# A change to a kernel

A Trainium2 kernel in Tile. Each change is traced through the code before it is run; then its result is given, and at the end why.

## The inputs

From the reference program:

~~~python
D_MODEL = 1024
BATCH = 1
SEQ = 256
DEPTH = 1
CHUNK = 64
Q_BLOCK = 128
MIX_WIDTH = D_MODEL
HG_WIDTH = MIX_WIDTH // 2
HG_HEADS = 4
HG_DK = HG_WIDTH // HG_HEADS
FOX_WIDTH = MIX_WIDTH - HG_WIDTH
FOX_HEADS = 8
FOX_DH = FOX_WIDTH // FOX_HEADS
IN_COLS = 4 * HG_WIDTH + 3 * FOX_WIDTH + FOX_HEADS
N_EXPERT_GROUPS = 4
EXPERTS_PER_GROUP = 4
N_EXPERTS = N_EXPERT_GROUPS * EXPERTS_PER_GROUP
TOP_K = 2
EXPERT_HIDDEN = D_MODEL // 2
NORM_EPS = 1e-6
NEG_INF = -1e30
DEPTH_2 = 2
RMS_EPS = 1e-6
D_FF = 2816
SSD_WIDTH = D_MODEL
SSD_HEADDIM = 64
SSD_HEADS = SSD_WIDTH // SSD_HEADDIM
SSD_GROUPS = 2
SSD_HPG = SSD_HEADS // SSD_GROUPS
SSD_STATE = 128
SSD_CONV = 5
SSD_CHUNK = 128
SSD_XBC = SSD_WIDTH + 2 * SSD_GROUPS * SSD_STATE
MLA_HEADS = 8
MLA_Q_LORA = D_MODEL // 4
MLA_KV_LORA = D_MODEL // 8
MLA_NOPE = 64
MLA_ROPE = 32
MLA_QK = MLA_NOPE + MLA_ROPE
MLA_V = 64
MLA_WIDTH = MLA_HEADS * MLA_V
ROPE_BASE = 10000.0
ATTN_BLOCK = 128
CONV_WIDTH = D_MODEL // 2
CONV_K = 3
def setup_inputs(seed=0):
    out = dict(first_inputs(seed))
    for name, value in second_inputs(seed + 1).items():
        if name != "x":
            out[name + "_2"] = value
    return out
def setup_inputs(seed=0):
    import zlib
    import numpy as np
    out = dict(_drawn_inputs(seed))
    spreads = {}
    factors = {'hg_norm': 2.831,
     'b_expert': 3.204,
     'mla_q_norm_2': 2.732,
     'mla_k_head_norm_2': 2.678,
     'b_group': 3.161}
    for name, (base, spread) in spreads.items():
        noise = np.random.default_rng([zlib.crc32(name.encode()), seed]).standard_normal(out[name].shape)
        drawn = base * np.exp(spread * noise) if base else spread * noise
        out[name] = __import__('jax').numpy.asarray(drawn.astype(out[name].dtype))
    for name, factor in factors.items():
        out[name] = (out[name] * factor).astype(out[name].dtype)
    return out
~~~

## The kernel

This version passes the check below. Parts that the changes do not touch are left out, as marked.

~~~python
import math
from contextlib import ExitStack
import numpy as np
import concourse.bacc as bacc
import concourse.bass as bass
import concourse.tile as tile
from concourse import bass_utils, mybir
F32 = mybir.dt.float32
F32R = mybir.dt.float32r
BF16 = mybir.dt.bfloat16
I32 = mybir.dt.int32
AF = mybir.ActivationFunctionType
OP = mybir.AluOpType
AX = mybir.AxisListType
PSUM = bass.MemoryType.PSUM
P = 128
T = 256
TB = 2
D = 1024
KT = 8
CH = 2048
EPS = 1e-6
DFF = 2816
NEG = -1e30
# ... lines 25 to 32 stand in the diff
    a = w[:, c0:c0 + n * P].reshape(k, P, n, P)
    return [np.ascontiguousarray(a[:, :, i].transpose(1, 0, 2)).reshape(P, k * P) for i in range(n)]
def _agroup(w, c0, n, kper):
    k = w.shape[0] // P
# ... lines 37 to 41 left out
def _pairs(bt):
    return [np.concatenate(bt[i:i + 2], axis=1) for i in range(0, len(bt), 2)]
# ... lines 44 to 46 left out
def _colstacked(parts):
    off, outs, pos = {}, [], 0
    for name, a in parts:
        off[name] = (pos, a.shape[1])
        outs.append(a)
        pos += a.shape[1]
    return off, np.ascontiguousarray(np.concatenate(outs, axis=1))
def layout(inp):
# ... lines 55 to 63 left out
    moe = []
# ... lines 65 to 67 left out
    out["wmoe"] = _stack(moe)
    for nm in ("ffn1", "ffn2"):
        for l in range(2):
            g, u, d = (f[f"{nm}_w_{s}_2"][l] for s in ("gate", "up", "down"))
# ... lines 72 to 74 left out
            for i in range(11):
                for j in (2 * i, 2 * i + 1):
                    ch.append(np.concatenate([gt[j], ut[j]], axis=1))
                ch.append(dn[i])
            out[f"{nm}_{l}"] = _stack(ch)
    for l in range(2):
# ... lines 81 to 87 left out
        wl = np.concatenate([w[:, 2592:2592 + 416], w[:, 2560:2592]], axis=1)
# ... lines 89 to 91 left out
        half = lambda a: _agroup(wo[a:a + 512], 0, 512, 4) + _agroup(wo[a:a + 512], 512, 512, 4)
        out[f"wout2_{l}"] = _stack(half(1536) + _agroup(wo[:1024], 0, 1024, 2) + half(1024))
# ... lines 94 to 122 left out
COL_SIZES = [("final", 8), ("attn_norm", 8), ("ffn_norm", 8), ("lb0", 4), ("lb1", 4), ("hg_norm", 1), ("fox_norm", 1),
             ("foxf", 64), ("wr", 160), ("fox_b", 1)]
# ... lines 125 to 131 left out
ROW_SIZES.append(("final", 1024))
def _offsets(sizes):
    off, pos = {}, 0
    for n, s in sizes:
        off[n] = (pos, s)
        pos += s
    return off, pos
COL_OFF, COL_N = _offsets(COL_SIZES)
ROW_OFF, ROW_N = _offsets(ROW_SIZES)
def constants():
# ... lines 142 to 152 left out
          ("inv", np.tile((10000.0 ** (-np.arange(16, dtype=np.float32) / np.float32(16))).astype(np.float32), (P, 1)))]
    c["cf"] = np.concatenate([a for _, a in fc], axis=1).astype(np.float32)
    lev = []
    for L in (1, 2, 4, 8, 16, 32, 64):
        s, t = i[:, None], i[None, :]
        lev.append(((s // (2 * L) == t // (2 * L)) & (s % (2 * L) < L) & (t % (2 * L) >= L)).astype(np.int32))
    c["lev"] = np.concatenate(lev, axis=1).astype(np.int32)
# ... lines 160 to 162 left out
class Weights:
    def __init__(self, sub):
        self.sub, self.hi, self.lo = sub, [], []
    def __call__(self, a, n):
        i, o = divmod(a, self.sub)
        return self.hi[i][:, o:o + n], self.lo[i][:, o:o + n]
class Kern:
    def __init__(self, tc, ctx, io):
        self.tc, self.nc, self.ctx, self.io = tc, tc.nc, ctx, io
# ... lines 172 to 176 left out
        self.wp = ep(name="wp", bufs=1)
        self.sm = ep(name="sm", bufs=3)
        self.ps = ep(name="ps", bufs=1, space=PSUM)
        self.X = [self.res.tile([P, D], F32, name=f"X{t}") for t in range(TB)]
        self.cf = self.const.tile([P, CF_N], F32, name="cf")
        self.colt = self.const.tile([P, COL_N], F32, name="colt")
        self.rowt = self.const.tile([P, ROW_N - D], F32, name="rowt")
        with tc.high_priority(offset=100000):
# ... lines 185 to 191 stand in the diff
    def half_X(self, h):
        s = slice(h * 512, (h + 1) * 512)
        for t in range(TB):
            self.nc.sync.dma_start(self.X[t][:, s], self.io["x"][t][:, s])
    def small_inputs(self):
        nc, rows = self.nc, self.io["rows"]
        nc.sync.dma_start(self.colt[:, 24:], self.io["cols"][:, 24:])
        nc.sync.dma_start(self.cf[:, P:], self.io["cf"][:, P:])
        nc.sync.dma_start(self.rowt, bass.AP(tensor=rows.tensor, offset=rows.offset, ap=[[0, P], [1, ROW_N - D]]))
# ... lines 201 to 203 left out
    def col(self, n, i=None):
        o, s = COL_OFF[n]
        return self.colt[:, o:o + s] if i is None else self.colt[:, o + i:o + i + 1]
    def row(self, n):
        o, m = ROW_OFF[n]
        return self.rowt[:, o:o + m]
    def bank(self, tag="wk", bufs=None):
        return self.ps.tile([P, 512], F32, name=tag, tag=tag, bufs=bufs or 4)
    def load(self, ap, n=CH, sub=1024, eng=None):
# ... lines 213 to 225 stand in the diff
                s = slice(a, a + sub)
                nc.scalar.copy(hi[:, :sub], raw[:, s])
# ... lines 228 to 245 stand in the diff
        nc.tensor.matmul(out, ah, bh, start=start, stop=False)
        nc.tensor.matmul(out, ah, bl, start=False, stop=False)
        nc.tensor.matmul(out, al, bh, start=False, stop=stop)
    def rsqrt(self, out, ss, scale, n, pool=True):
# ... lines 250 to 258 left out
    def newton(self, out, v, y, c):
        nc = self.nc
        nc.vector.tensor_scalar(c.bitcast(I32), v.bitcast(I32), 1, None, op0=OP.logical_shift_right)
        nc.vector.tensor_scalar(y.bitcast(I32), c.bitcast(I32), -1.0, float(0x5F3759DF), op0=OP.mult, op1=OP.add)
# ... lines 263 to 266 left out
    def urgent(self):
        return self.tc.high_priority(offset=URGENT)
    def add_to_X(self, t, n, ps, scale):
        x = self.X[t][:, n * 512:(n + 1) * 512]
# ... lines 271 to 275 left out
    def half_T(self, h):
        nc = self.nc
        for k in range(4 * h, 4 * h + 4, 2):
            ps = self.bank()
            for t in range(TB):
                for j in range(2):
                    nc.tensor.transpose(ps[:, j * T + t * P:j * T + (t + 1) * P],
                                        self.X[t][:, (k + j) * P:(k + j + 1) * P], self.ident)
            yield k, ps
    def half_parts(self, h):
        out = []
        for n in "hl":
            a = self.act.tile([P, 4, T], F32R, name=f"x{n}{h}", tag=f"x{n}{h}")
            out.append([a[:, i] for i in range(4)])
        return out
    def enter(self, h):
        gain = self.gains[0]
        if gain is None:
            return
        if h == 0:
            self.xT = ([], [])
        nc = self.nc
        xh, xl = self.xT
        hi, lo = self.half_parts(h)
        xh += hi
        xl += lo
        for k, ps in self.half_T(h):
            with self.urgent():
                for j in range(2):
                    g = self.fin[:, k + j:k + j + 1] if gain == "fin" else self.col(gain, k + j)
                    s = slice(j * T, (j + 1) * T)
# ... lines 307 to 309 left out
        if h == 1:
            self.gains.pop(0)
    def inv_rms(self, pool=True):
        nc = self.nc
        ss = self.sm.tile([P, 2, TB], F32, name="ss")
        inv = self.sm.tile([P, TB], F32, name="inv")
        for n in range(2):
            for t in range(TB):
                junk = self.act.tile([P, 512], BF16, name="junk")
                nc.scalar.activation(junk, self.X[t][:, n * 512:(n + 1) * 512], AF.Square, accum_out=ss[:, n, t:t + 1])
# ... lines 320 to 322 left out
    def bcast(self, inv, pool=None):
        nc = self.nc
        ps = self.bank("acc")
# ... lines 326 to 329 left out
        nc.scalar.copy(o, ps[:, :T])
        return o
    def ffn(self, w, final=False):
        with self.tc.tile_pool(name="ffn", bufs=1) as fp:
            self._ffn(fp, self.io[w], final)
    def final_norm(self, fp):
        nc, rows = self.nc, self.io["rows"]
        row = fp.tile([P, D], F32, name="final")
        nc.scalar.dma_start(row, bass.AP(tensor=rows.tensor, offset=rows.offset + ROW_OFF["final"][0],
                                         ap=[[0, P], [1, D]]))
        inv = self.inv_rms()
        for t in range(TB):
            nc.vector.scalar_tensor_tensor(self.X[t], self.X[t], inv[:, t:t + 1], row, op0=OP.mult, op1=OP.mult)
        inv1 = self.inv_rms()
        nc.vector.tensor_tensor(inv, inv, inv1, op=OP.mult)
        return inv
    def _ffn(self, fp, ap, final):
        nc = self.nc
# ... lines 348 to 354 stand in the diff
        self.enter(1)
        for part in range(2):
            self.projB(first[part][:, :T], w, part * 1024, xh, xl, 4, 8)
        inv = self.final_norm(fp) if final else self.inv_rms()
        def hidden(gate, up=None):
            gu = fp.tile([P, 2, T], F32, name="gu", bufs=2)
            if up is None:
                nc.vector.tensor_tensor(gu, gate.rearrange("p (a t) -> p a t", a=2),
                                        invb.unsqueeze(1).to_broadcast([P, 2, T]), op=OP.mult)
            else:
                nc.vector.tensor_tensor(gu[:, 0], gate[:, :T], invb, op=OP.mult)
                nc.vector.tensor_tensor(gu[:, 1], up[:, :T], invb, op=OP.mult)
# ... lines 367 to 372 left out
            nc.scalar.copy(hh, h)
            nc.vector.tensor_sub(hl, h, hh.bitcast(F32))
            return hh, hl
        def gate_up(j):
            w = self.load(ap[3 * (j // 2) + j % 2])
            ps = self.bank()
            for part in range(2):
                self.projB(ps[:, part * T:(part + 1) * T], w, part * 1024, xh, xl)
            return ps
        def down(i, hs, acc):
            w = self.load(ap[3 * i + 2])
            for n in range(2):
                for t in range(TB):
                    ts = slice(t * P, (t + 1) * P)
# ... lines 387 to 394 left out
        ahead = 4 if final else 2
        ps = [first] + [(gate_up(j),) for j in range(1, ahead)]
# ... lines 397 to 399 left out
        for j in range(2, 23):
            if ahead <= j < 22:
                hs.append(hidden(gate_up(j)))
            if j % 2 == 0:
                if acc is None:
                    acc = [[self.bank("acc") for _ in range(2)] for _ in range(TB)]
                down(j // 2 - 1, hs[:2], acc)
                hs = hs[2:]
# ... lines 408 to 413 stand in the diff
        for c in range(2):
            w = self.load(w_ap[c])
            for k in range(4):
                kk = c * 4 + k
                for t in range(TB):
                    ts = slice(t * P, (t + 1) * P)
                    self.mm3(ps[t], xh[kk][:, ts], xl[kk][:, ts], *w(k * 512, 512), kk == 0, kk == KT - 1)
                if k % 2 and between is not None:
                    between(c * 4 + k)
        return ps
    def _block1(self, mp):
        nc, io = self.nc, self.io
        win, wout = io["win"], io["wout"]
        lev = mp.tile([P, 7 * P], I32, name="lev")
        v = mp.tile([P, TB, 512], F32, name="hv")
        self.enter(0)
        xh, xl = self.xT
        def between(k):
            if k == 1:
                with self.tc.high_priority(offset=AHEAD):
# ... lines 434 to 436 left out
        self.fine = True
        ps = self.projA(win[4:6], xh, xl, "acc", between)
        self.fine = False
        with self.tc.high_priority(offset=AHEAD):
            self.small_inputs()
            nc.sync.dma_start(lev, io["lev"])
        self.setup()
        inv = self.inv_rms()
# ... lines 445 to 464 left out
        f = mp.tile([P, 4, T], F32, name="hf", tag="C", bufs=2)
# ... lines 466 to 486 left out
        H = dict(kT=kT, b=b, qT=qT, lev=lev, S=mp.tile([P, 4, TB, P], F32, name="S"),
# ... lines 488 to 495 left out
        logits, turn, values = self.fox_steps(mp, fq, fk, fv, cum, fo)
# ... lines 497 to 521 left out
        ps = self.projA(win[12:14], xh, xl, "acc", during_values)
# ... lines 523 to 525 left out
        ps = self.projA(win[6:8], xh, xl, "acc", during_gate)
        post = []
        gates = mp.tile([P, TB, 512], F32, name="hg", tag="fq")
# ... lines 529 to 535 left out
        self.slots = [s for h in range(2) for s in zip(*self.half_parts(h))]
# ... lines 537 to 547 left out
        self.head_norm(mp, o, 4, P, post=post)
# ... lines 549 to 567 left out
    def hgrn_levels(self, mp, H):
        C = self.hgrn_factors(mp, H, 0)
        yield
        self.hgrn_diag(H)
        for li in range(8):
            ahead = self.hgrn_factors(mp, H, li + 1) if li < 7 else None
            yield
            self.hgrn_scores(H, li, C)
            C = ahead
        yield
    def hgrn_factors(self, mp, H, li):
        nc = self.nc
        L = 128 >> li
        n = 512 // L
        view = lambda a: a.rearrange("p h (n two l) -> p (h n) two l", two=2, l=L)
        C = mp.tile([P, 4, T], F32, name="C", tag="C", bufs=2)
# ... lines 584 to 616 left out
        ps = self.bank()
# ... lines 618 to 646 left out
    def fox_steps(self, mp, fq, fk, fv, cum, o):
# ... lines 648 to 654 left out
        def logits(u):
# ... lines 656 to 659 left out
            for j, h in enumerate(hs):
# ... lines 661 to 666 left out
        def turn(u):
            p = st.pop(("p", u))
            ps = self.bank()
            for i in range(4):
                s = slice(i * P, (i + 1) * P)
                nc.tensor.transpose(ps[:, s], p[:, s], self.ident)
            pt = st["t", u] = self.t512(mp, "pt")
            self.evacuate(pt, ps, u % 2)
        def values(u):
            t, n, hs = heads(u)
            pt = st.pop(("t", u))
            ps = self.bank()
            nb = t + 1
            for j, h in enumerate(hs):
                for s in range(nb):
                    i = j * nb + s
                    nc.tensor.matmul(ps[:, j * 96:(j + 1) * 96], pt[:, i * P:(i + 1) * P],
                                     fv[:, s, h * 65:h * 65 + 96], start=s == 0, stop=s == nb - 1)
            pair = o[:, t].rearrange("p (a two) d -> p a two d", two=2)
            _, par, j0 = units[u]
            self.normalise_heads(mp, pair[:, j0:j0 + len(hs), par], ps, len(hs))
        return logits, turn, values
    def more_raw(self, n):
        self.morectx = self.tc.tile_pool(name="more", bufs=1)
        self.more, self.nmore = self.morectx.__enter__(), n
    def fewer_raw(self):
# ... lines 693 to 728 stand in the diff
        hi, lo = self.xtok[n]
        x = self.X[t][:, n * 512:(n + 1) * 512]
        last = n == 1 and t == 1
        def turn(n, t):
# ... lines 733 to 744 stand in the diff
        if n == 1 and t == 0:
            turn(0, 1)
            route(0, 0)
            route(0, 1)
        if last:
            turn(1, 0)
            route(1, 0)
            turn(1, 1)
            route(1, 1)
        with self.urgent():
            nc.scalar.copy(hi[:, t], x)
            if not last:
                nc.vector.tensor_tensor(lo[:, t], x, hi[:, t].bitcast(F32), op=OP.subtract)
        if last:
# ... lines 759 to 781 stand in the diff
        m = mp.tile([P, n, 1], F32, name=name + "m")
        nc.vector.tensor_reduce(m[:, :, 0], p, axis=AX.X, op=OP.max)
        sc = mp.tile([P, n, 4], F32, name=name + "s")
        nc.vector.tensor_tensor(sc, p, m.to_broadcast([P, n, 4]), op=OP.is_equal)
        nc.vector.tensor_tensor(sc, sc, self.cfs("w4").unsqueeze(1).to_broadcast([P, n, 4]), op=OP.mult)
        ms = mp.tile([P, n, 1], F32, name=name + "k")
        nc.vector.tensor_reduce(ms[:, :, 0], sc, axis=AX.X, op=OP.max)
        oh = mp.tile([P, n, 4], F32, name=name + "o")
        nc.vector.tensor_tensor(oh, sc, ms.to_broadcast([P, n, 4]), op=OP.is_equal)
        return m, oh
    def route(self, mp, inv):
        nc = self.nc
        lt = mp.tile([20, T], F32, name="Lt")
        for t in range(TB):
            nc.vector.tensor_copy(lt[:, t * P:(t + 1) * P], self.rps[t][:20, :P])
        ps = self.bank()
        L = mp.tile([P, TB, 5, 4], F32, name="L")
        for t in range(TB):
            nc.tensor.transpose(ps[:, 20 * t:20 * t + 20], lt[:, t * P:(t + 1) * P], self.ident[:20, :20])
        for t in range(TB):
            nc.vector.scalar_tensor_tensor(L[:, t].rearrange("p g e -> p (g e)"), ps[:, 20 * t:20 * t + 20], inv[:, t:t + 1],
                                           self.row("br"), op0=OP.mult, op1=OP.add)
        m1, o1 = self.first_max(mp, "p1", L.rearrange("p t g e -> p (t g) e"), TB * 5)
        m1, o1 = (a.rearrange("p (t g) e -> p t g e", t=TB) for a in (m1, o1))
        e2 = mp.tile([P, TB, 4, 4], F32, name="rp2")
        for t in range(TB):
            nc.vector.scalar_tensor_tensor(e2[:, t], o1[:, t, 1:5], NEG, L[:, t, 1:5], op0=OP.mult, op1=OP.add)
        m2, o2 = self.first_max(mp, "p2", e2.rearrange("p t g e -> p (t g) e"), TB * 4)
        m2, o2 = (a.rearrange("p (t g) e -> p t g e", t=TB) for a in (m2, o2))
        sel = mp.tile([P, TB, 4, 4], F32, name="rsel")
        selb = mp.tile([P, TB, 16], BF16, name="rselb")
        oh = o1[:, :, 0].unsqueeze(3).to_broadcast([P, TB, 4, 4])
        nc.vector.tensor_tensor(sel, o1[:, :, 1:5], o2, op=OP.add)
        nc.vector.tensor_tensor(sel, sel, oh, op=OP.mult)
        nc.vector.tensor_copy(selb, sel.rearrange("p t g e -> p t (g e)"))
        cn = self.bank()
        for t in range(TB):
            r = cn[:, 16 * t:16 * t + 16]
            if t:
                nc.tensor.matmul(r, self.onesb, selb[:, 0], start=True, stop=False)
            nc.tensor.matmul(r, self.exclb, selb[:, t], start=t == 0, stop=True)
        for t in range(TB):
            nc.tensor.matmul(cn[:, 32:48], self.onesb, selb[:, t], start=t == 0, stop=t == 1)
# ... lines 825 to 840 stand in the diff
        nc.scalar.activation(eg, eg, AF.Exp)
        nc.vector.tensor_reduce(pg[:, :, 0], eg, axis=AX.X, op=OP.add)
        r = mp.tile([P, TB, 4, 1], F32, name="rr")
        den = mp.tile([P, TB, 4], F32, name="rden")
        nc.vector.tensor_tensor(r, m2, m1[:, :, 1:5], op=OP.subtract)
        nc.scalar.activation(r, r, AF.Exp)
        for t in range(TB):
            nc.vector.tensor_scalar(den[:, t], r[:, t, :, 0], 1.0, pg[:, t], op0=OP.add, op1=OP.mult)
        nc.vector.reciprocal(den, den)
        iv = R["inv"].unsqueeze(2)
        nc.vector.tensor_tensor(den, den, iv.to_broadcast([P, TB, 4]), op=OP.mult)
        w = mp.tile([P, TB, 4, 4], F32, name="rw")
        for t in range(TB):
            nc.vector.tensor_tensor(w[:, t], o2[:, t], r[:, t].to_broadcast([P, 4, 4]), op=OP.mult)
        nc.vector.tensor_tensor(w, o1[:, :, 1:5], w, op=OP.add)
        nc.vector.tensor_tensor(w, w, R["oh"], op=OP.mult)
        gt = mp.tile([P, TB, 8, 3], F32, name="gate3")
        for t in range(TB):
            wt = w[:, t].rearrange("p g e -> p (g e)").rearrange("p (i j) -> p i j", j=2)
            nc.vector.tensor_tensor(w[:, t], w[:, t], den[:, t].unsqueeze(2).to_broadcast([P, 4, 4]), op=OP.mult)
            nc.vector.tensor_copy(gt[:, t, :, 0:2], wt)
            nc.vector.tensor_copy(gt[:, t, :, 2:3], R["inv"][:, t:t + 1].unsqueeze(1).to_broadcast([P, 8, 1]))
        gp = mp.tile([P, TB, 8, 2, 3], F32R, name="gatep")
        nc.scalar.copy(gp[:, :, :, 0], gt)
# ... lines 865 to 881 stand in the diff
                                            self.cfs("iota")[:, :SLOTS].unsqueeze(1).to_broadcast([P, 4, SLOTS]),
                                            pos[:, t, 4 * g:4 * g + 4].to_broadcast([P, 4, SLOTS]), op=OP.is_equal)
        def gather(g, k):
            pm, x = groups[g]["pm"], groups[g]["x"]
            ps = self.bank()
            for j in range(2):
                hi, lo = self.xtok[(k + j) // 4]
                s = slice((k + j) % 4 * P, ((k + j) % 4 + 1) * P)
                r = ps[:, j * T:(j + 1) * T]
                for t in range(TB):
                    nc.tensor.matmul(r, hi[:, t, s], pm[:, t], start=t == 0, stop=False)
                    nc.tensor.matmul(r, lo[:, t, s], pm[:, t], start=False, stop=t == 1)
            with self.urgent():
                nc.scalar.activation(x[:, k], ps[:, :T], AF.Copy, scale=self.col("ffn_norm", k))
# ... lines 896 to 901 stand in the diff
                    nc.tensor.matmul(ps[:, 6 * i:6 * i + 6], G["pm"][:, t, i * P:(i + 1) * P],
                                     R["gp"][:, t, 2 * g + i].rearrange("p a b -> p (a b)"), start=t == 0, stop=t == 1)
            gv = mp.tile([P, 2, 2, 3], F32, name="gsv", bufs=2)
            nc.vector.tensor_copy(gv.rearrange("p i a b -> p (i a b)"), ps[:, :12])
            for j in range(2):
                h = slice(64 * j, 64 * j + 64)
                nc.vector.tensor_tensor(gs[h, 2 * g:2 * g + 2, 0:1], gv[h, :, 0, j:j + 1], gv[h, :, 1, j:j + 1], op=OP.add)
            nc.vector.tensor_tensor(gs[:, 2 * g:2 * g + 2, 1:2], gv[:, :, 0, 2:3], gv[:, :, 1, 2:3], op=OP.add)
            ps = self.bank()
            for i in range(2):
                for t in range(TB):
                    nc.tensor.transpose(ps[:, i * T + t * P:i * T + (t + 1) * P],
                                        G["pm"][:, t, i * P:(i + 1) * P].bitcast(F32), self.ident)
            nc.scalar.copy(G["pt"].rearrange("p i t -> p (i t)"), ps)
        def two(out, x, c, wt, a, first, last):
            for j in range(2):
                h = slice(64 * j, 64 * j + 64)
                nc.tensor.matmul(out[h], x[:, c + 64 * j:c + 64 * j + 64], wt[j](a, 512), start=first, stop=last)
        def half(i, part, between=None):
# ... lines 921 to 927 stand in the diff
                    two(ps, x[:, 4 * c + k], i % 2 * P, wt, k * 512, c == 0 and k == 0, c == 1 and k == 3)
            return ps
        def hidden(i, gate, up):
            sg = mp.tile([P, 512], F32, name="msg", bufs=1)
            h = mp.tile([P, 512], F32, name="mh", bufs=2)
            with self.urgent():
                nc.scalar.activation(sg, gate, AF.Silu, scale=gs[:, i, 1:2])
                nc.vector.scalar_tensor_tensor(h, up, gs[:, i, 0:1], sg, op0=OP.mult, op1=OP.mult)
            return h
        def hidden_T(h):
# ... lines 938 to 941 left out
            with self.urgent():
                nc.scalar.copy(ht, ps)
            return ht
# ... lines 945 to 953 stand in the diff
                    yh, yl = (mp.tile([P, 512], F32R, name=f"y{a}{i % 2}{n}") for a in "hl")
                    with self.urgent():
                        nc.scalar.copy(yh, acc[n])
                        nc.vector.tensor_sub(yl, acc[n], yh.bitcast(F32))
                    G["y"].append((n, i % 2, yh, yl))
        def place(g, n):
            G = groups[g]
            y = [a for a in G["y"] if a[0] == n]
            for t in range(TB):
                ps = self.bank()
                for q, (_, i, yh, yl) in enumerate(y):
                    sl = G["pt"][:, i, t * P:(t + 1) * P]
# ... lines 966 to 980 stand in the diff
                for n in range(2):
                    place(i // 2 - 1, n)
# ... lines 983 to 991 stand in the diff
        for n in range(2):
            place(3, n)
    def setup(self):
# ... lines 995 to 1005 left out
        self.fin = c.tile([P, KT], F32, name="fin")
        nc.vector.tensor_tensor(self.fin, self.col("final"), self.col("ffn1_norm0"), op=OP.mult)
        self.wr = c.tile([P, KT, 20], F32, name="wr")
        nc.vector.tensor_tensor(self.wr, self.col("wr").rearrange("p (k e) -> p k e", k=KT),
                                self.col("ffn_norm").unsqueeze(2).to_broadcast([P, KT, 20]), op=OP.mult)
        self.maskb = []
        for nm in ("low", "excl"):
            m = c.tile([P, P], BF16, name=f"mask_{nm}")
            nc.vector.tensor_scalar(m, self.cfs(nm), NEG, None, op0=OP.mult)
            self.maskb.append(m)
# ... lines 1016 to 1026 left out
    def mix_tables(self):
# ... lines 1028 to 1032 left out
        posi = c.tile([P, TB], I32, name="posi")
        nc.scalar.dma_start(posi, self.io["pos"])
# ... lines 1035 to 1039 left out
            nc.vector.tensor_scalar(ang[:, 1, t], self.cfs("inv"), posf[:, t:t + 1], None, op0=OP.mult)
# ... lines 1041 to 1043 left out
        big = 12582912.0
        nc.vector.tensor_scalar(kk, kk, big, None, op0=OP.add)
        nc.vector.tensor_scalar(kk, kk, -big, None, op0=OP.add)
# ... lines 1047 to 1062 left out
        ps = self.bank(tag)
# ... lines 1064 to 1069 left out
        return mp.tile([P, T], F32, name=name, tag="t256", bufs=6)
    def t512(self, mp, name):
        return mp.tile([P, 512], F32, name=name, tag="t512", bufs=self.n512)
# ... lines 1073 to 1076 left out
    def _mix(self, l, mp):
        nc, io = self.nc, self.io
# ... lines 1079 to 1091 left out
        inv = self.inv_rms()
# ... lines 1093 to 1119 left out
        def X(c):
# ... lines 1121 to 1193 left out
                nc.vector.tensor_tensor(pp[:, 1:T + 1], o, cv["at"][i], op=OP.mult)
# ... lines 1195 to 1203 left out
                nc.vector.tensor_tensor(y, o, cv["at"][i], op=OP.mult)
# ... lines 1205 to 1207 left out
        ps = self.bank()
# ... lines 1209 to 1236 left out
    def parts(self, mp):
        return self.slots.pop(0) if self.slots else self.ring_parts(mp)
    def ring_parts(self, mp):
        return (mp.tile([P, T], F32R, name="oh", tag="oh", bufs=4), mp.tile([P, T], F32R, name="ol", tag="ol", bufs=4))
    def out_tile(self, acc, wt, i, hh, hl, first, last, tail=None):
# ... lines 1242 to 1247 left out
    def out_proj(self, acc, w, c0, ops, first, last, tail=None):
        n = len(ops)
        for j in range(0, n, 2):
            wt = self.load(w[c0 + j // 2])
# ... lines 1252 to 1261 left out
    def ssd_prepare(self, l, mp, lat):
# ... lines 1263 to 1265 left out
        raw, ab, dt, ld, nd = mk("dtraw"), mk("dtab"), mk("dt"), mk("dtln"), mk("dtna")
# ... lines 1267 to 1272 left out
        nc.vector.scalar_tensor_tensor(dt, raw, 0.0, ab, op0=OP.max, op1=OP.add)
# ... lines 1274 to 1288 left out
        up = self.bank()
# ... lines 1290 to 1299 left out
        return dict(tgt=tgt, src=src, u=u, tx=tx)
# ... lines 1301 to 1324 left out
    def ssd_scan(self, l, mp, S, xs, zs, wout, mla, cv):
        nc = self.nc
        xt, xu, cb = S["xt"], S["xu"], S["cb"]
        inv = mp.tile([P, 2, TB], F32, name="ginv")
        ssq = mp.tile([P, 2, T], F32, name="ssq", tag="v65")
        slots = [s for h in range(2) for s in zip(*self.half_parts(h))]
        def decay(i):
            ms = []
            for d in range(2):
                tgt, src = S["tgt"][d], S["src"][d]
                gp = self.bank()
# ... lines 1336 to 1402 left out
        def project_others(c, ops, n, tag):
            wt = self.load(wout[c + n], eng=nc.gpsimd)
# ... lines 1405 to 1441 left out
        inv = mp.tile([P, 2, TB], F32, name="linv")
# ... lines 1443 to 1452 left out
        return dict(lat=lat, ss=ss)
    def mla_project(self, l, mp, M):
        nc, io = self.nc, self.io
# ... lines 1456 to 1504 left out
        inv = mp.tile([P, 2, 16], F32, name="hinv")
# ... lines 1506 to 1515 left out
    def mla_steps(self, mp, M):
# ... lines 1517 to 1540 left out
        def turn(u):
# ... lines 1542 to 1547 left out
        def values(u):
            t, h = u // 4, u % 4 * 2
            pt = st.pop(u)
# ... lines 1551 to 1563 left out
    def evacuate(self, out, ps, vector):
        with self.urgent():
            if vector:
                self.nc.vector.tensor_copy(out, ps)
            else:
                self.nc.scalar.copy(out, ps)
    def softmax(self, mp, p, ps, n, scale):
# ... lines 1571 to 1575 left out
        for j in range(n):
            s = slice(j * w, (j + 1) * w)
# ... lines 1578 to 1584 left out
    def head_norm(self, mp, o, nh, dh, ts=(0, 1), post=None):
# ... lines 1586 to 1589 left out
        inv = mp.tile([P, 16], F32, name="oinv", bufs=2)[:, :n]
        for i, t in enumerate(ts):
            sq = self.t512(mp, "osq")[:, :w]
            nc.scalar.activation(sq, o[:, t].rearrange("p h d -> p (h d)"), AF.Square)
            nc.vector.tensor_reduce(ss[:, i * nh:(i + 1) * nh], sq.rearrange("p (h d) -> p h d", h=nh), axis=AX.X, op=OP.add)
        self.rsqrt(inv, ss, 1.0 / dh, n)
        for i, t in enumerate(ts):
            nc.vector.tensor_tensor(o[:, t], o[:, t], inv[:, i * nh:(i + 1) * nh].unsqueeze(2).to_broadcast([P, nh, dh]),
                                    op=OP.mult)
            if post is not None:
                of = o[:, t].rearrange("p h d -> p (h d)")
                nc.vector.tensor_tensor(of, of, post[t], op=OP.mult)
    def head_T(self, mp, o, nh, dh, gain):
# ... lines 1603 to 1605 left out
        for i in range(w // P):
# ... lines 1607 to 1610 left out
            hh, hl = self.parts(mp)
# ... lines 1612 to 1614 left out
            ops.append((hh, hl))
        return ops
    def plan(self, phases):
        self.gains = []
        for ph in phases:
            if ph[0] == "block1":
                self.gains.append("attn_norm")
            elif ph[0] == "mix":
                self.gains.append(f"mix_norm{ph[1]}")
            elif ph[0] == "ffn":
                self.gains.append("fin" if len(ph) > 2 else f"{ph[1][:4]}_norm{ph[1][5]}")
        self.gains.append(None)
    def store(self, out):
        for n in range(2):
            for t in range(TB):
                s = slice(n * 512, (n + 1) * 512)
                self.nc.sync.dma_start(out[t * P:(t + 1) * P, s], self.X[t][:, s])
def body(tc, io, out, phases):
    with ExitStack() as ctx:
        k = Kern(tc, ctx, io)
        k.plan(phases)
        for ph in phases:
            getattr(k, ph[0])(*ph[1:])
        k.store(out)
# ... lines 1639 to 1645 stand in the diff
    with tile.TileContext(nc) as tc:
        body(tc, io, out, phases)
    return nc
def kernel(**inputs):
# ... lines 1650 to 1653 left out
~~~

## The check

Each version is built for the chip and then run in the instruction-level simulator with its race detector on. The run must end, and the outputs must be finite and agree with the reference within bounds. A version can fail by a data race, a semaphore race, a deadlock, NaN or inf, wrong values, a read of memory that it has not written, or a refusal by the build. The simulator fills memory that was never written with NaN and refuses most reads of bytes that still belong to an earlier tile. Tile gives a tile its slot at its first write; tiles of one tag take their slots in the order in which the code first writes them, while other ready work may be reordered; a deadlock over slots is found when the kernel is built.

## Change 1, to the kernel above

~~~diff
--- before.py
+++ after.py
@@ -25,8 +25,9 @@
 AHEAD = 300
 URGENT = 500
 NRAW = 3
-NMORE = 5
-NWHOLE = 13
+NMORE = 7
+WHOLE = "mmmmrrrmmmppppp"
+EARLY = 13
 SLOTS = 64
 def _btiles(w, c0, n):
     k = w.shape[0] // P
@@ -185,7 +186,7 @@
             self.half_X(0)
             nc.scalar.dma_start(self.cf[:, :P], io["cf"][:, :P])
             nc.scalar.dma_start(self.colt[:, :24], io["cols"][:, :24])
-        self.turn, self.nmore, self.ready, self.slots, self.fine, self.first = 0, 0, [], [], False, None
+        self.turn, self.nmore, self.slots, self.fine = 0, 0, [], False
         self.ident = self.cfs("ident")
         self.nhalf = self.const.tile([P, 2], F32, name="nhalf")
         nc.gpsimd.memset(self.nhalf, -0.5)
@@ -213,13 +214,10 @@
         nc = self.nc
         w = Weights(sub)
         with self.tc.high_priority(offset=AHEAD):
-            if self.ready:
-                raw = self.ready.pop(0)
-            else:
-                raw = self.raw()
-                for a in range(0, n, sub if self.fine else n):
-                    s = slice(a, a + (sub if self.fine else n))
-                    nc.sync.dma_start(raw[:, s], ap[:, s])
+            raw = self.raw()
+            for a in range(0, n, sub if self.fine else n):
+                s = slice(a, a + (sub if self.fine else n))
+                nc.sync.dma_start(raw[:, s], ap[:, s])
             for a in range(0, n, sub):
                 hi = self.wp.tile([P, 1024], F32R, name="hi", tag="hi", bufs=5)
                 lo = self.wp.tile([P, 1024], F32R, name="lo", tag="lo", bufs=5)
@@ -228,18 +226,6 @@
                 (eng or nc.vector).tensor_tensor(lo[:, :sub], raw[:, s], hi[:, :sub].bitcast(F32), op=OP.subtract)
                 w.hi.append(hi)
                 w.lo.append(lo)
-        return w
-    def load_apart(self, ap):
-        nc = self.nc
-        w = Weights(CH)
-        raw = self.raw(False)
-        hi, lo = (self.more.tile([P, CH], F32R, name=f"more{i}", tag="more", bufs=NMORE) for i in range(2))
-        nc.sync.dma_start(raw, ap)
-        for a in range(0, CH, 1024):
-            s = slice(a, a + 1024)
-            nc.scalar.copy(hi[:, s], raw[:, s])
-            nc.vector.tensor_sub(lo[:, s], raw[:, s], hi[:, s].bitcast(F32))
-        w.hi, w.lo = [hi], [lo]
         return w
     def mm3(self, out, ah, al, bh, bl, start, stop):
         nc = self.nc
@@ -348,7 +334,7 @@
         if final:
             self.enter(0)
         xh, xl = self.xT
-        w, self.first = self.first or self.load(ap[0]), None
+        w = self.load(ap[0])
         first = [self.bank("acc") for _ in range(2)]
         for part in range(2):
             self.projB(first[part][:, :T], w, part * 1024, xh, xl, 0, 4)
@@ -408,6 +394,7 @@
     def block1(self):
         self.n512 = 6
         with self.tc.tile_pool(name="blk1", bufs=1) as mp:
+            self.blk = mp
             self._block1(mp)
     def projA(self, w_ap, xh, xl, tag="wk", between=None):
         ps = [self.bank(tag) for _ in range(TB)]
@@ -693,36 +680,52 @@
         self.morectx.__exit__(None, None, None)
         self.nmore = 0
     def raw(self, more=None):
-        self.turn = (self.turn + 1) % (NRAW + self.nmore)
-        if more if more is not None else self.turn < self.nmore:
+        if more is None:
+            self.turn = (self.turn + 1) % (NRAW + self.nmore)
+            more = self.turn < self.nmore
+        if more:
             return self.more.tile([P, CH], F32, name="more", tag="more", bufs=NMORE)
         return self.wp.tile([P, CH], F32, name="raw", tag="raw", bufs=NRAW)
-    def prefetch(self, aps):
-        out = []
-        for ap in aps:
-            out.append(self.raw(True))
-            self.nc.sync.dma_start(out[-1], ap)
-        return out
     def moe(self):
         with self.tc.tile_pool(name="moe", bufs=1) as mp:
             self._moe(mp)
-    def whole(self, ap, last=False):
-        self.wturn = (self.wturn + 1) % NWHOLE
+    def fetch(self, c, kind):
+        ap = self.io["wmoe"][c]
+        if kind != "p":
+            t = self.raw(kind == "m")
+            self.nc.sync.dma_start(t, ap)
+            return lambda a, n: t[:, a:a + n]
+        parts = []
+        for i, tag in enumerate(("hi", "lo")):
+            h = self.wp.tile([P, 1024], F32, name=f"whole{i}", tag=tag, bufs=5)
+            self.nc.sync.dma_start(h, ap[:, i * 1024:(i + 1) * 1024])
+            parts.append(h)
+        return lambda a, n: parts[a // 1024][:, a % 1024:a % 1024 + n]
+    def whole(self, c, p):
+        if p:
+            return self.fetch(c, "p")
+        if c in self.early:
+            return self.early.pop(c)
+        last = c >= 84
+        n, self.wturn = self.wturn, self.wturn + 1
+        kinds = WHOLE.replace("p", "") if last else WHOLE
         with self.tc.high_priority(offset=AHEAD):
-            if last or self.wturn < NRAW + NMORE:
-                t = self.raw()
-                self.nc.sync.dma_start(t, ap)
-                return lambda a, n: t[:, a:a + n]
-            parts = []
-            for i, tag in enumerate(("hi", "lo")):
-                h = self.wp.tile([P, 1024], F32, name=f"whole{i}", tag=tag, bufs=5)
-                self.nc.sync.dma_start(h, ap[:, i * 1024:(i + 1) * 1024])
-                parts.append(h)
-            return lambda a, n: parts[a // 1024][:, a % 1024:a % 1024 + n]
+            return self.fetch(c, kinds[n % len(kinds)])
+    def moe_chunks(self):
+        for i in range(9):
+            if i < 8:
+                for part in range(2):
+                    for c in range(2):
+                        for j in range(2):
+                            yield 6 * (2 * i + j) + 2 * part + c
+            if i:
+                for c in range(2):
+                    for j in range(2):
+                        yield 6 * (2 * i - 2 + j) + 4 + c
     def moe_enter(self, n, t):
         nc = self.nc
         if n == 0 and t == 0:
-            self.xT = self.raw().rearrange("p (k t) -> p k t", k=KT)
+            self.xT = [self.blk.tile([P, 4, T], F32, name="xrt", tag="C", bufs=2) for _ in range(2)]
             self.xtok, self.rps = [], []
         if t == 0:
             self.xtok.append([self.act.tile([P, TB, 512], F32R, name=f"xt{p}{n}", tag=f"x{p}{n}") for p in "hl"])
@@ -733,12 +736,12 @@
             ps = self.bank()
             for k in range(4):
                 nc.tensor.transpose(ps[:, k * P:(k + 1) * P], self.X[t][:, (4 * n + k) * P:(4 * n + k + 1) * P], self.ident)
-            self.evacuate(self.xT[:, 4 * n:4 * n + 4, t * P:(t + 1) * P], ps.rearrange("p (k t) -> p k t", k=4), n == t)
+            self.evacuate(self.xT[n][:, :, t * P:(t + 1) * P], ps.rearrange("p (k t) -> p k t", k=4), n == t)
         def route(n, t):
             if n == 0:
                 self.rps.append(self.bank())
             for k in range(4 * n, 4 * n + 4):
-                nc.tensor.matmul(self.rps[t][:20, :P], self.wr[:, k], self.xT[:, k, t * P:(t + 1) * P],
+                nc.tensor.matmul(self.rps[t][:20, :P], self.wr[:, k], self.xT[n][:, k - 4 * n, t * P:(t + 1) * P],
                                  start=k == 0, stop=k == KT - 1)
         if n == 0 and t == 1:
             turn(0, 0)
@@ -759,23 +762,26 @@
             nc.vector.tensor_tensor(lo[:, t], x, hi[:, t].bitcast(F32), op=OP.subtract)
     def _moe(self, mp):
         nc = self.nc
-        self.wturn = -1
+        self.early, self.wturn = {}, EARLY
+        with self.tc.high_priority(offset=1500):
+            for i, c in zip(range(EARLY), self.moe_chunks()):
+                self.early[c] = self.fetch(c, WHOLE[i])
         with self.urgent():
             inv = self.inv_rms()
             R = self.route(mp, inv)
-        self.moe_pass(mp, R, 0)
-        ap = self.io["ffn1_0"]
-        self.first = self.load_apart(ap[0])
-        ready = self.prefetch([ap[i] for i in (1, 3)])
+        first = self.moe_pass(mp, R, 0)
+        next(first)
+        R["gp"] = self.gates(mp, R)
         n = nc.values_load(R["big"][0:1, 0:1], min_val=0, max_val=T)
-        self.nmore = 0
         self.more_passes(mp, R, n, 1)
-        self.ready, self.nmore = ready, NMORE
+        for _ in first:
+            pass
     def more_passes(self, mp, R, n, p):
         if p * SLOTS >= T:
             return
         with self.tc.If(n > p * SLOTS, preferred_fallthrough_block=False):
-            self.moe_pass(mp, R, p)
+            for _ in self.moe_pass(mp, R, p):
+                pass
             self.more_passes(mp, R, n, p + 1)
     def first_max(self, mp, name, p, n):
         nc = self.nc
@@ -825,16 +831,14 @@
         pos = mp.tile([P, TB, 16, 1], F32, name="rpos")
         nc.vector.scalar_tensor_tensor(pos.rearrange("p t e o -> p (t e o)"), cn[:, :32], 1.0,
                                        sel.rearrange("p t g e -> p (t g e)"), op0=OP.add, op1=OP.mult)
-        tot = mp.tile([P, 16], F32, name="rtot")
-        nc.vector.tensor_copy(tot, cn[:, 32:48])
-        return dict(L=L, m1=m1, o1=o1, m2=m2, o2=o2, oh=oh, pos=pos, tot=tot, inv=inv)
+        big = mp.tile([P, 1], F32, name="rbig")
+        nc.vector.tensor_reduce(big, cn[:, 32:48], axis=AX.X, op=OP.max)
+        bigi = mp.tile([P, 1], I32, name="rbigi")
+        nc.vector.tensor_copy(bigi, big)
+        return dict(L=L, m1=m1, o1=o1, m2=m2, o2=o2, oh=oh, pos=pos, big=bigi, inv=inv)
     def gates(self, mp, R):
         nc = self.nc
         L, m1, o1, m2, o2 = (R[n] for n in ("L", "m1", "o1", "m2", "o2"))
-        big = mp.tile([P, 1], F32, name="rbig")
-        nc.vector.tensor_reduce(big, R["tot"], axis=AX.X, op=OP.max)
-        R["big"] = mp.tile([P, 1], I32, name="rbigi")
-        nc.vector.tensor_copy(R["big"], big)
         eg = mp.tile([P, TB, 4], F32, name="eg")
         pg = mp.tile([P, TB, 1], F32, name="pgs")
         nc.vector.tensor_tensor(eg, L[:, :, 0], m1[:, :, 0].to_broadcast([P, TB, 4]), op=OP.subtract)
@@ -865,17 +869,15 @@
         nc.vector.tensor_tensor(gp[:, :, :, 1], gt, gp[:, :, :, 0].bitcast(F32), op=OP.subtract)
         return gp
     def moe_pass(self, mp, R, p):
-        nc, w = self.nc, self.io["wmoe"]
+        nc = self.nc
         pos = R["pos"]
         if p:
             pos = mp.tile([P, TB, 16, 1], F32, name="rpos2")
             nc.vector.tensor_scalar(pos, R["pos"], float(-SLOTS * p), None, op0=OP.add)
-        gs = mp.tile([P, 8, 2], F32, name="gslot")
         groups = {}
         def start(g):
-            G = groups[g] = dict(pm=mp.tile([P, TB, 4 * SLOTS], F32R, name="pm", bufs=2),
-                                 x=mp.tile([P, KT, 4 * SLOTS], F32, name="xg", bufs=2),
-                                 pt=mp.tile([P, 2, T], F32R, name="pT", bufs=2), y=[])
+            G = groups[g] = dict(pm=mp.tile([P, TB, 4 * SLOTS], F32R, name="pm", bufs=1 if p else 2, tag=f"pm{p > 0}"),
+                                 x=mp.tile([P, KT, 4 * SLOTS], F32, name="xg", bufs=1 if p else 2, tag=f"xg{p > 0}"), y=[])
             with self.urgent():
                 for t in range(TB):
                     nc.vector.tensor_tensor(G["pm"][:, t].rearrange("p (e s) -> p e s", e=4),
@@ -896,6 +898,7 @@
                 nc.vector.tensor_scalar(x[:, k + 1], ps[:, T:], self.col("ffn_norm", k + 1), None, op0=OP.mult)
         def slots(g):
             G = groups[g]
+            G["pt"] = mp.tile([P, 2, T], F32R, name="pT", bufs=2)
             ps = self.bank()
             for i in range(2):
                 for t in range(TB):
@@ -921,7 +924,7 @@
             x = groups[i // 2]["x"]
             ps = self.bank()
             for c in range(2):
-                wt = [self.whole(w[6 * (2 * i + j) + 2 * part + c], p or i == 7) for j in range(2)]
+                wt = [self.whole(6 * (2 * i + j) + 2 * part + c, p) for j in range(2)]
                 for k in range(4):
                     if between is not None and k % 2 == 0:
                         between(4 * c + k)
@@ -945,9 +948,9 @@
         def down(i, ht):
             G, acc = groups[i // 2], [self.bank("acc") for _ in range(2)]
             wt = [None, None]
-            for n, c in ((0, 0), (0, 1), (1, 0), (1, 1)) if i == 7 else ((0, 0), (1, 0), (0, 1), (1, 1)):
+            for n, c in ((0, 0), (0, 1), (1, 0), (1, 1)) if i == 7 and not p else ((0, 0), (1, 0), (0, 1), (1, 1)):
                 if wt[c] is None:
-                    wt[c] = [self.whole(w[6 * (2 * i + j) + 4 + c], p or i == 7) for j in range(2)]
+                    wt[c] = [self.whole(6 * (2 * i + j) + 4 + c, p) for j in range(2)]
                 for k in range(2):
                     two(acc[n], ht, (2 * c + k) * P, wt[c], k * 1024 + n * 512, c == 0 and k == 0, c == 1 and k == 1)
                 if c == 1:
@@ -966,15 +969,19 @@
                     nc.tensor.matmul(ps, sl, yh, start=q == 0, stop=False)
                     nc.tensor.matmul(ps, sl, yl, start=False, stop=q == 1)
                 self.add_to_X(t, n, ps, 1.0)
-        start(0)
-        for k in (0, 2):
-            gather(0, k)
+        def begin(g):
+            start(g)
+            for k in range(0, KT, 2):
+                gather(g, k)
+        begin(0)
+        yield
+        gs = mp.tile([P, 8, 2], F32, name="gslot")
         h = None
         for i in range(9):
             if i < 8:
-                gate = half(i, 0, (lambda k: gather(0, k + 4) if k < 4 else None) if i == 0 else None)
-            if i == 0 and p == 0:
-                R["gp"] = self.gates(mp, R)
+                if p and i and i % 2 == 0:
+                    begin(i // 2)
+                gate = half(i, 0)
             if i:
                 ht = hidden_T(h)
             if i >= 3 and i % 2 == 1 and i < 8:
@@ -983,9 +990,10 @@
             if i < 8:
                 if i % 2 == 0:
                     slots(i // 2)
-                elif i < 7:
+                ahead = i % 2 and i < 7 and not p
+                if ahead:
                     start(i // 2 + 1)
-                up = half(i, 1, (lambda k: gather(i // 2 + 1, k)) if i % 2 and i < 7 else None)
+                up = half(i, 1, (lambda k: gather(i // 2 + 1, k)) if ahead else None)
                 h = hidden(i, gate, up)
             if i:
                 down(i - 1, ht)
@@ -1639,7 +1647,7 @@
 PHASES = [("more_raw", NMORE), ("block1",), ("moe",), ("ffn", "ffn1_0", True), ("fewer_raw",),
           ("mix_tables",), ("mix", 0), ("ffn", "ffn2_0"), ("ffn", "ffn1_1"), ("mix", 1), ("ffn", "ffn2_1")]
 def build(arrs, phases=PHASES):
-    nc = bacc.Bacc("TRN2", target_bir_lowering=False, num_devices=1)
+    nc = bacc.Bacc("TRN2", target_bir_lowering=False, num_devices=1, dynamic_dma_scratch_size=1024)
     io = {n: nc.dram_tensor(f"in_{n}_dram", a.shape, mybir.dt.from_np(a.dtype), kind="ExternalInput").ap()
           for n, a in arrs.items()}
     out = nc.dram_tensor("out_0_dram", (T, D), F32, kind="ExternalOutput").ap()
~~~

### Trace

1. The hunks in order.
 - Constants: `NMORE` 5 to 7; `NWHOLE` gives way to `WHOLE` (15 letters) and `EARLY = 13`.
 - `__init__`: `ready` and `first` dropped.
 - `load`: the `ready` branch is gone; `load_apart` deleted.
 - `_ffn`: plain `self.load(ap[0])`.
 - `block1`: stores `self.blk`.
 - `raw`: the turn advances only when `more` is None; `prefetch` deleted.
 - `fetch`, `whole`, `moe_chunks`: tags "more", "raw", "hi", "lo".
 - `moe_enter`: `xT` becomes two tiles with tag "C" in the block1 pool.
 - `_moe`: 13 early fetches; pass 0 is a generator, with the `If` passes run in its middle.
 - `route`/`gates`: `big` moves into `route`.
 - `moe_pass`: pm and xg tags split by p, pT allocated later, gslot after the yield, `begin`.
 - `down`: chunk order for i == 7 depends on p.
 - `build`: `dynamic_dma_scratch_size=1024`.

2. Removed names. The users of `self.first` and `self.ready` were `_ffn`, `load` and `_moe`, and all three are edited. `NWHOLE`, `prefetch` and `load_apart` have no printed user left. `R["tot"]` was read only in `gates`, where its lines are removed.

3. Does `moe_chunks` match the order of use? At i=0 it yields part 0 with c=0: chunks 0, 6; c=1: 1, 7; part 1: 2, 8, 3, 9. At i=1 it yields 12, 18, 13, 19 and then 14, which makes thirteen. `half(i, part)` asks for `6 * (2 * i + j) + 2 * part + c` in c, j order. `down(0)` comes only after `half(1, 1)`, as the generator has it. All thirteen keys are popped, and the next request, 20, takes `n = 13`.

4. Do the early fetches fit? `WHOLE[0:13]` is four m, three r, three m, three p. That is 7 of 7 "more", 3 of 3 "raw", and 3 of 5 each of "hi" and "lo". Items 13 and 14 are p and fill hi/lo to five; item 15 is m and reuses chunk 0's slot after `half(0, 0)`. Block1's loads come earlier in code and are released by their own copies, subtractions and matmuls, so priority 1500 cannot close a cycle.

5. Can the `If` passes starve? Pass 0 is suspended with 3 hi and 3 lo held, leaving 2 of each. With p set, `whole` returns `fetch(c, "p")`, one hi and one lo per chunk. In `half`, c=0 takes two pairs, its eight matmuls finish, and c=1 takes two more: at most two pairs live. In `down` with p the order is (0,0),(1,0),(0,1),(1,1). Chunk 0's pair has its last read before chunk 1's is fetched. In code order the old i == 7 order has four pairs live; `if i == 7 and not p` avoids that. Slots come from a free pool, so the three held ones do not block the rest. These passes use neither "raw" nor "more".

6. Other tiles across the suspension. Pass 0 has run `begin(0)`: pm and xg under "pmFalse" and "xgFalse", two buffers each. The `If` passes write "pmTrue" and "xgTrue". Their gslot (one buffer) comes before pass 0's in code, because `gs = mp.tile(...)` follows `yield`. pT is now taken in `slots`, which pass 0 has not yet reached. The y, msg and mh tiles of pass 0 are also first written later. No held tile shares an exhausted tag.

7. p > 0 with one pm and one xg. At i=2 `begin(1)` rewrites pm; group 0's pm was last read by `slots(0)` at i=0, and its xg by `half(1, 1)`. i=4 and i=6 repeat this. `begin` precedes `gate = half(i, 0)`. At i=0 the earlier `begin(0)` serves and `p and i` skips. pT has two buffers: `slots(2)` at i=4 follows `place(0)` at i=3, and `slots(3)` at i=6 follows `place(1)` at i=5. Each pT is written in `slots` before `place` reads it.

8. p = 0. `ahead` holds at i=1, 3, 5, starting groups 1, 2, 3. Group 2 at i=3 takes xg 0's slot, last read at i=1. Group 0 is gathered for k = 0, 2, 4, 6 inside `begin(0)`, covering all eight. `R["gp"]` is set after `next(first)` and before any `slots`, in the `If` too.

9. The tail. Before i=7 there are 56 + 24 = 80 requests. n=80..87 use the ten-letter string: m m m m r r r m. `down(6)` has c below 84, so n=88..91 give 13, 14, 0, 1 mod 15: p p m m. `down(7)`, n=92..95, gives m m r r, four live together. Requests are consumed in fetch order, so each tag's oldest tile frees first.

10. `xT` in tag "C". Each tile is [P, 4, T], the same shape as "hf" and "C", with bufs=2. Tile 0 is written by `turn(0, t)` and tile 1 by `turn(1, t)`. `route` reads `self.xT[n][:, k - 4 * n, ...]`, indices 0 to 3, after the turn that writes the columns it reads. All four routes finish in `moe_enter`, called from the output projection; the call lines are left out, but `self.blk` is the block1 pool. The final ffn resets `xT` in `enter(0)`.

11. `big`. A VectorE max over `cn[:, 32:48]` has one PSUM input, which is legal, and follows the two matmuls filling those columns. The int32 copy feeds `values_load` after `route`. The copied tile has its writer.

12. Banks. "wk" four and "acc" four are unchanged. `begin` borrows one wk bank per gather while no gate is held, and acc is taken only in `down`. No bank is held across the yield.

13. Numbers. `If` passes add to X before pass 0. `inv` and xtok were formed earlier, so only the addition order changes.

14. Space. "more" grows by 2 × 8192 = 16384 B and the scratch should fall from 16384 to 1024 B, so block1 nets +1024 B. The moe pool gains one pm (2048) and one xg (8192). Its printed large tiles are pm 6144, xg 24576, pT 4096, y 16384, msg 2048 and mh 4096 = 57344 B, plus ht and small ones. wp is 65536, more 57344, X 8192, the x parts and junk 17408. Those sum to 205824 of 228352 B, leaving 22528 B for const, sm, ht and route tiles. The rest is left out, so the total cannot be closed. The Trainium skill's SBUF page ties the 16 KiB carveout to descriptors for DMAs issued from GpSimd. Every printed `dma_start` is on sync or scalar, and `eng=nc.gpsimd` is a `tensor_tensor` only.

15. Weighing. No race, stale read or slot cycle was found. The riskiest new access is the `If` passes' use of hi/lo while three early pairs are held; `((0, 0), (1, 0), (0, 1), (1, 1))` for p, with two free slots, closes it. What remains is the unseen part of the space sum and the small scratch, a refusal by the build if anything. The forecast is a pass.

Verdict before the run: it passes the check (chance of passing: 77 in 100).

### Result

The version deadlocked.

~~~text
DeadlockException: Deadlock detected!
Tile more_5878 (needed by I-5879, InstDMACopy from kernel.py::696) is waiting for a slot of tag 'more' (without tag= or offset=, a tile's tag is its name) of pool 'more' (bufs=7); all of that tag's slots are held by more_1636, more_1638, more_1640, more_1642, more_1650, more_1652, more_1654.
Tile raw_5930 (needed by I-5931, InstDMACopy from kernel.py::696) is waiting for a slot of tag 'raw' (without tag= or offset=, a tile's tag is its name) of pool 'wp' (bufs=3); all of that tag's slots are held by raw_1644, raw_1646, raw_1648.
Tile pm_6126 (needed by I-6128, InstTensorTensor from kernel.py::883) is waiting for a slot of tag 'pmFalse' of pool 'moe' (bufs=2); all of that tag's slots are held by pm_1729, pm_5835.
Tile whole0_1872 (needed by I-1819, BassTileConditionalBlock from kernel.py::782) is waiting for a slot of tag 'hi' of pool 'wp' (bufs=5); only 3 of that tag's slots are held (by whole0_1656, whole0_1660, whole0_1664), but this control-flow block can't start until as many are free as its body uses.
If the tiles on a line above must be live at the same time, raise bufs= for their tag or give some of them another tag.
  line 1659, in kernel: nc = build(arrs)
  line 1654, in build: with tile.TileContext(nc) as tc:
~~~

## Trying a fix

The last tile line is the root: the conditional block I-1819 cannot start until as many "hi" slots are free as its body uses. Three of five are held by `whole0_1656`, `whole0_1660` and `whole0_1664`, so two are too few. `EARLY = 13` reaches the letters 10, 11 and 12 of `WHOLE`, all "p", whose tiles pass 0 reads only after the `If`. Step 5 of the trace counted a shared free pool inside the body and missed this entry condition. `more_5878`, `raw_5930` and `pm_6126` belong to pass 0 behind the block; they wait on tiles that pass 0 itself must read. One repair is to leave "hi", and equally "lo", unheld at the block. Stopping the early fetches before the first "p" does that without new space; separate tags would cost SBUF.

~~~diff
--- before.py
+++ after.py
@@ -28,5 +28,5 @@
 NMORE = 7
 WHOLE = "mmmmrrrmmmppppp"
-EARLY = 13
+EARLY = 10
 SLOTS = 64
 def _btiles(w, c0, n):
~~~

Ten early fetches take seven "more" and three "raw" slots, tags the `If` bodies never use, so all five "hi" and "lo" slots can come free. `wturn` starts at 10, so every request keeps its kind; the three "p" chunks are fetched in pass 0 after the block. At the block pass 0 holds only its own pm and xg tags and no bank. The unseen space total and the small scratch remain possible refusals, so a pass is likely, not certain. Chance of passing: 80 in 100.

The patched version passed the check.

The pass confirms that leaving the three "p" chunks out of the early fetches cures the deadlock; the patched version was not run on a chip. It gives up only their fetch ahead of the `If`; ten chunks still come early and pass 0 stays split. The forecast's "holds only its own pm and xg tags" is too narrow: the seven "more" and three "raw" slots are held there too. The two runs show only that two free slots of "hi" are too few and that five are enough; they do not show that every slot must be unheld.

## Why change 1 failed

The rule comes from the message: a control-flow block "can't start until as many are free as its body uses". In the kernel before the change, `self.moe_pass(mp, R, 0)` stood in full before the `If`. The body took its weights only from "raw" slots, with `self.nmore = 0`, while the weight tiles held across it sat under "more".

On a chip. The build stops while the instructions are being ordered, so no program exists and nothing reaches a chip.

The trace in hindsight. Step 5 went wrong: "Slots come from a free pool, so the three held ones do not block the rest". It counted two live pairs by running the body's tiles one after another, and never asked what must be free before the block starts as a unit. The printed code showed both halves: `next(first)` and `self.more_passes(mp, R, n, 1)` stand before `for _ in first`, and `fetch(c, "p")` uses the tags of the early `p` fetches.

Step 6's "No held tile shares an exhausted tag" is false for the same reason, since it omitted the early "hi" and "lo" tiles. Step 4 ruled out a cycle with block1's loads only, leaving the block untested. Step 15 named the right access but closed it with the chunk order in `down`, and expected at worst a refusal by the build over space or scratch. The request order in steps 3 and 9 holds, and the patched version keeps it because `wturn` starts at `EARLY`.

To carry over. When tiles are written before a `tc.If` and read after it, list the tags they hold and compare the slots left with the slots that the block's body uses from those tags. Unless those readers can be scheduled ahead of the block, it must be able to start before any of them runs.
